# A change to a kernel

A Trainium2 kernel in raw Bass. Each change is traced through the code before it is run; then its result is given, and at the end why.

## The inputs

From the reference program:

~~~python
D_MODEL = 1024
BATCH = 1
SEQ = 1024
DEPTH = 1
BRANCH_WIDTH = D_MODEL // 2
N_BRANCHES = 3
GM_CHUNK = 128
GM_GROUPS = 8
GM_GROUP_DIM = BRANCH_WIDTH // GM_GROUPS
DN_HEADS = 4
DN_HEAD_DIM = BRANCH_WIDTH // DN_HEADS
DN_CHUNK = 64
CONV_WIDTH = 4
SB_HEADS = 8
SB_HEAD_DIM = BRANCH_WIDTH // SB_HEADS
SB_BLOCK = 128
D_FF = 4 * D_MODEL
NORM_EPS = 1e-6
PROJ_SIZES = (BRANCH_WIDTH, BRANCH_WIDTH, BRANCH_WIDTH, BRANCH_WIDTH, BRANCH_WIDTH, BRANCH_WIDTH, DN_HEADS, DN_HEADS, BRANCH_WIDTH, BRANCH_WIDTH, BRANCH_WIDTH, N_BRANCHES * D_MODEL)
P_IN = 9 * BRANCH_WIDTH + 2 * DN_HEADS + N_BRANCHES * D_MODEL
kernel_name = "hybrid_gated_gmlp_deltanet_stickbreaking"
_drawn_inputs = setup_inputs
def setup_inputs(seed: int = 0) -> dict:
    key = jax.random.key(seed)
    ks = jax.random.split(key, 16)
    f32 = jnp.float32
    nrm = lambda k, shp: jax.random.normal(k, shp, f32)
    x = nrm(ks[0], (BATCH, SEQ, D_MODEL))
    norm_g = 1.0 + 0.05 * nrm(ks[1], (DEPTH, 4, D_MODEL))
    w_in = nrm(ks[2], (DEPTH, D_MODEL, P_IN)) * D_MODEL ** -0.5
    b_in = 0.01 * nrm(ks[3], (DEPTH, P_IN))
    sgu_ln_g = 1.0 + 0.05 * nrm(ks[4], (DEPTH, BRANCH_WIDTH))
    sgu_ln_b = 0.01 * nrm(ks[5], (DEPTH, BRANCH_WIDTH))
    w_spatial = nrm(ks[6], (DEPTH, GM_GROUPS, GM_CHUNK, GM_CHUNK)) * GM_CHUNK ** -0.5
    b_spatial = 1.0 + 0.05 * nrm(ks[7], (DEPTH, GM_GROUPS, GM_CHUNK))
    conv_w = nrm(ks[8], (DEPTH, CONV_WIDTH, 3 * BRANCH_WIDTH)) * CONV_WIDTH ** -0.5
    a_log = jnp.log(jax.random.uniform(ks[9], (DEPTH, DN_HEADS), f32, 1.0, 16.0))
    dt = jnp.exp(jax.random.uniform(ks[10], (DEPTH, DN_HEADS), f32, float(np.log(1e-3)), float(np.log(1e-1))))
    dt_bias = dt + jnp.log(-jnp.expm1(-dt))
    dn_norm_g = 1.0 + 0.05 * nrm(ks[11], (DEPTH, DN_HEAD_DIM))
    w_branch = nrm(ks[12], (DEPTH, N_BRANCHES, BRANCH_WIDTH, D_MODEL)) * BRANCH_WIDTH ** -0.5
    w_out = nrm(ks[13], (DEPTH, D_MODEL, D_MODEL)) * D_MODEL ** -0.5
    w_ff1 = nrm(ks[14], (DEPTH, D_MODEL, D_FF)) * D_MODEL ** -0.5
    w_ff2 = nrm(ks[15], (DEPTH, D_FF, D_MODEL)) * D_FF ** -0.5
    return {"x": x, "norm_g": norm_g, "w_in": w_in, "b_in": b_in,
            "sgu_ln_g": sgu_ln_g, "sgu_ln_b": sgu_ln_b, "w_spatial": w_spatial, "b_spatial": b_spatial,
            "conv_w": conv_w, "a_log": a_log, "dt_bias": dt_bias, "dn_norm_g": dn_norm_g,
            "w_branch": w_branch, "w_out": w_out, "w_ff1": w_ff1, "w_ff2": w_ff2}
def setup_inputs(seed=0):
    import zlib
    import numpy as np
    out = dict(_drawn_inputs(seed))
    spreads = {}
    factors = {'b_in': 4.605, 'sgu_ln_g': 4.056, 'sgu_ln_b': 8.0, 'b_spatial': 2.834, 'dn_norm_g': 2.815}
    for name, (base, spread) in spreads.items():
        noise = np.random.default_rng([zlib.crc32(name.encode()), seed]).standard_normal(out[name].shape)
        drawn = base * np.exp(spread * noise) if base else spread * noise
        out[name] = jnp.asarray(drawn.astype(out[name].dtype))
    for name, factor in factors.items():
        out[name] = (out[name] * factor).astype(out[name].dtype)
    return out
~~~

## The kernel

This version passes the check below. Parts that the changes do not touch are left out, as marked.

~~~python
import concourse.bass as bass
from concourse import mybir
from contextlib import ExitStack
import numpy as np
P = 128
D = 1024
S = 1024
KT = D // P
HALF = 512
BW = 512
EPS = 1e-6
NCH = S // P
N_SB = 6
# ... lines 14 to 19 left out
N_PAIRS = 72
# ... lines 21 to 30 left out
N_CONST = C_LEV + N_LEV
V_NORM = 0
V_BIN = V_NORM + 32
V_LNG = V_BIN + 60
# ... lines 35 to 40 left out
V_BSP = V_BBD + 8
N_COLS = V_BSP + 4 * P
def hybrid_decoder_layer(nc, xT, w_stream, w_bd, w_spT, cols_in, consts_in, outT):
    f32, f32r, bf16 = mybir.dt.float32, mybir.dt.float32r, mybir.dt.bfloat16
    ACT, ALU = mybir.ActivationFunctionType, mybir.AluOpType
    ds = bass.ds
# ... lines 47 to 51 left out
    def sb(name, shape, dt=f32):
        return scope[0].enter_context(nc.sbuf_tensor(name, shape, dt))
    def sem(name):
        return top.enter_context(nc.semaphore(name))
    with top:
        consts = sb("consts", [P, N_CONST, P])
        cols = sb("cols", [P, N_COLS])
        ident = consts[:, C_ID, :]
        ones = sb("ones", [P, P])
        eps_tile = sb("eps", [P, 1])
        eps = eps_tile[:]
        up_incl, up_strict, lo_incl = consts[:, C_UPI, :], consts[:, C_UPS, :], consts[:, C_LOI, :]
        w_raw = [sb(f"w_raw{s}", [P, KT * P]) for s in range(2)]
        w_hi = [sb(f"w_hi{s}", [P, KT, P], f32r) for s in range(2)]
        w_lo = [sb(f"w_lo{s}", [P, KT, P], f32r) for s in range(2)]
        act_hi = sb("act_hi", [P, KT, S], f32r)
        act_lo = sb("act_lo", [P, KT, S], f32r)
        bd_g = sb("bd_g", [P, 4, NCH])
        bd_beta = sb("bd_beta", [P, 4, NCH])
        bd_gc = sb("bd_gc", [P, 4, NCH])
        bd_egc = sb("bd_egc", [P, 4, NCH])
        early = ExitStack()
# ... lines 74 to 85 stand in the diff
            bd = sb("bd", [P, NCH, 8])
            bt = [sb(f"bt{s}", [P, 4, NCH]) for s in range(5)]
        scope[0] = ExitStack()
# ... lines 89 to 127 left out
        with scope[0]:
            g_w = sb("g_w", [P, 8, P])
            g_v = sb("g_v", [P, 4, S])
            g_u = sb("g_u", [P, 4, S])
            g_sq = [sb(f"g_sq{s}", [P, HALF]) for s in range(2)]
            g_mean = sb("g_mean", [P, S])
            g_rstd = sb("g_rstd", [P, S])
            g_vt = sb("g_vt", [P, NCH, P])
            g_n = sb("g_n", [P, S])
            g_y = [sb(f"g_y{s}", [P, S]) for s in range(2)]
        early.close()
        scope[0] = ExitStack()
        with scope[0]:
            y_hi = sb("y_hi", [P, 8, S], f32r)
            y_lo = sb("y_lo", [P, 8, S], f32r)
            m_acc = sb("m_acc", [P, 2, S])
# ... lines 144 to 148 left out
        with outer:
            scope[0] = outer
            mixed = sb("mixed", [P, KT, S])
            sum_sq = sb("sum_sq", [P, S])
            scope[0] = ExitStack()
            with scope[0]:
                n_sq = [sb(f"n_sq{s}", [P, S]) for s in range(3)]
                n_rstd = sb("n_rstd", [P, S])
                n_h = [sb(f"n_h{s}", [P, S]) for s in range(4)]
# ... lines 158 to 167 left out
        g_bank = [bank("gemm0"), bank("gemm1")]
        z_bank = [bank("z0"), bank("z1")]
        c_bank = bank("cumsum")
        o_bank = bank("attn_out")
        d_bank = [bank("dn0"), bank("dn1")]
        cum_bank = [c_bank, d_bank[0]]
        s_bank = [z_bank[0], z_bank[1], d_bank[1]]
        ones_set, cols_loaded = sem("ones_set"), sem("cols_loaded")
        loaded = sem("loaded")
        raw_loaded = [sem(f"raw_loaded{s}") for s in range(2)]
        hi_ready = [sem(f"hi_ready{s}") for s in range(2)]
        lo_ready = [sem(f"lo_ready{s}") for s in range(2)]
        blk_done = [sem(f"blk_done{s}") for s in range(2)]
        half_ready = sem("half_ready")
# ... lines 182 to 194 stand in the diff
        w_sq, w_added = sem("w_sq"), sem("w_added")
        dn_loaded, dn_conv, dn_silu, dn_sq = sem("dn_loaded"), sem("dn_conv"), sem("dn_silu"), sem("dn_sq")
        dn_chain = sem("dn_chain")
# ... lines 198 to 219 left out
        x1_ready = [sem(f"x1_ready{q}") for q in ("_even", "_odd")]
# ... lines 221 to 224 left out
        def tile_of(t, k):
            return t[:, ds(k, 1), :].rearrange("p k s -> p (k s)")
        def settle(eng):
            eng.sem_inc(apart, 1)
        def end_phase(eng, k):
            eng.drain().then_inc(phase, 1)
            eng.wait_ge(phase, 5 * k)
        def leave_phase(pe):
            pe.drain().then_inc(phase, 1)
# ... lines 234 to 249 stand in the diff
            t = slice(HALF * hf, HALF * hf + HALF)
            nc.tensor.matmul(g_bank[hf][:], w_hi[s][:, k, :], a_hi[:, k, t], start=(k == 0), stop=False)
            nc.tensor.matmul(g_bank[hf][:], w_hi[s][:, k, :], a_lo[:, k, t], start=False, stop=False)
            last = nc.tensor.matmul(g_bank[hf][:], w_lo[s][:, k, :], a_hi[:, k, t], start=False, stop=(k == KT - 1))
            if k == KT - 1:
                last.then_inc(half_ready if hf == 0 else blk_done[s], 1)
        def product_half(pe, n, s, hf, a_hi, a_lo, fills, ready=None):
            pe.wait_ge(bank_read[hf], 1 + fills)
            for k in range(KT):
                if ready is not None and hf == 0:
                    pe.wait_ge(*ready(k))
                product_step(pe, n, s, hf, k, a_hi, a_lo)
        def wait_half(eng, n, s, hf, halves):
            if hf == 0:
# ... lines 264 to 279 stand in the diff
        def sp_block(sp, n, s):
            load_weights(sp, n + 1, s)
            store_projection(sp, n, s)
        def act_block(act, n, s, func):
            take_projection(act, n, s, 0, func)
            take_projection(act, n, s, 1, func)
            split_hi(act, n + 1, s)
        def pe_block(pe, n, s, a_hi, a_lo, extra):
            for hf in range(2):
                product_half(pe, n, s, hf, a_hi, a_lo, 2 * n + s + extra)
# ... lines 290 to 293 left out
        def split_y_hi(act, p):
            act.wait_ge(y_ld[p // 2], 16)
            nc.scalar.activation(y_upper(p), y_lower(p).bitcast(f32), ACT.Copy).then_inc(yh_ready, 1)
        def split_y_lo(dve, p):
            dve.wait_ge(yh_ready, p + 1)
            nc.vector.tensor_tensor(y_lower(p), y_lower(p).bitcast(f32), y_upper(p).bitcast(f32), ALU.subtract).then_inc(yl_ready, 1)
# ... lines 300 to 324 left out
        def pe_beside(pe, b):
            for step in b.steps():
                blk, r = divmod(step, 16)
                hf, k = divmod(r, 8)
                n, s = b.n0 + blk // 2, blk % 2
                if k == 0:
                    pe.wait_ge(bank_read[hf], 1 + 2 * n + s)
                product_step(pe, n, s, hf, k, act_hi, act_lo)
        def act_beside(act, b):
            for step in b.steps():
                blk, r = divmod(step, 16)
                n, s = b.n0 + blk // 2, blk % 2
                if r == 7:
                    take_projection(act, n, s, 0, b.funcs[blk // 2])
                if r == 15:
                    take_projection(act, n, s, 1, b.funcs[blk // 2])
                    if b.funcs[blk // 2] == ACT.Gelu and s == 1:
                        exp_ln_tables()
                    split_hi(act, n + 1, s)
# ... lines 344 to 387 stand in the diff
                nc.scalar.activation(out[:, HALF * hf:HALF * hf + HALF], d_bank[hf][:], ACT.Ln, scale=scale, bias=eps).then_inc(ln_ready, 1)
            act.wait_ge(ln_ready, 2 * i + 2)
            nc.scalar.activation(out[:], out[:], ACT.Exp, scale=-0.5).then_inc(rstd_ready, 1)
# ... lines 391 to 416 left out
        def add_residual(ve, k):
            ve.wait_ge(n_chain, k + 1)
            ve.wait_ge(x_ld[k // 2], 16)
            ve.tensor_tensor(mixed[:, k, :], mixed[:, k, :], x_fin[:, k, :], ALU.add).then_inc(x1_ready[k % 2], 1)
        def add_output(ve, k):
            ve.wait_ge(n_chain, KT + k + 1)
            ve.wait_ge(x_ld[k // 2], 32)
            ve.tensor_tensor(x_fin[:, k, :], x_fin[:, k, :], mixed[:, k, :], ALU.add).then_inc(out_ready[k % 2], 1)
# ... lines 425 to 441 stand in the diff
                sp.wait_ge(stored[s], 1 + 16 * N_SB)
            end_phase(sp, 1)
            with sp.Fori(0, 4) as i:
# ... lines 445 to 452 left out
            for s in range(2):
                sp.wait_ge(stored[s], 1 + 16 * PAIR_DN)
# ... lines 455 to 474 left out
            for s in range(2):
                sp.wait_ge(stored[s], 1 + 16 * PAIR_SG)
# ... lines 477 to 493 left out
            for s in range(2):
                sp.wait_ge(stored[s], 1 + 16 * PAIR_BR)
            end_phase(sp, 4)
            for i in range(2):
                for q in range(6):
                    n, s = PAIR_BR + 3 * i + q // 2, q % 2
                    load_weights(sp, n + 1, s)
                    for r in range(4):
# ... lines 502 to 504 left out
                        if (i, q) != (0, 0) or r >= 2:
                            sp.wait_ge(bank_read[r % 2], 1 + 2 * PAIR_BR + 12 * i + 2 * q + r // 2)
                            load_gate(sp, i, q, r)
            end_phase(sp, 5)
            for r in range(4):
                sp.dma_start(x_fin[:, 2 * r:2 * r + 2, :], xT[2 * r:2 * r + 2].rearrange("k p s -> p k s")).then_inc(x_ld[r], 16)
# ... lines 511 to 513 left out
            for k in range(KT):
                sp.wait_ge(x1_ready[k % 2], k // 2 + 1)
                sp.dma_start(x1T[k], mixed[:, k, :]).then_inc(x1_st, 16)
            sp.wait_ge(x1_st, 16 * KT)
            end_phase(sp, 6)
            with sp.Fori(PAIR_FF, N_PAIRS - 1) as n:
                for s in range(2):
                    load_weights(sp, n + 1, s)
# ... lines 522 to 524 left out
            for k in range(KT):
                sp.wait_ge(out_ready[k % 2], k // 2 + 1)
                sp.dma_start(outT[k], x_fin[:, k, :]).then_inc(out_st, 16)
            sp.wait_ge(out_st, 16 * KT)
# ... lines 529 to 546 stand in the diff
            nc.scalar.activation(bd_beta[:], bd[:, :, 0:4].rearrange("p n h -> p h n"), ACT.Sigmoid).then_inc(small, 1)
            act.wait_ge(small, 6)
            nc.scalar.activation(bt[2][:], bt[1][:], ACT.Exp).then_inc(small, 1)
            act.wait_ge(small, 7)
            nc.scalar.activation(bt[2][:], bt[2][:], ACT.Ln, bias=1.0).then_inc(small, 1)
            for h in range(4):
                last = nc.scalar.activation(bt[3][:, h, :], cols[:, V_ALOG + h:V_ALOG + h + 1].broadcast_to([P, NCH]), ACT.Exp)
            last.then_inc(small, 1)
            act_block(act, N_SB - 1, 0, ACT.Identity)
            act.wait_ge(small, 12)
            nc.scalar.activation(bt[4][:], bd_gc[:], ACT.Exp).then_inc(small, 1)
# ... lines 558 to 563 left out
            with act.Fori(0, 4) as i:
                b = Beside(PAIR_AT + 2 * i, AT_SLOTS, (ACT.Identity,) * 2)
                act_beside(act, b)
                for hf in range(2):
                    act.wait_ge(at_vt, 2 * i + hf + 1)
                    nc.scalar.activation(a_v[:, 4 * hf:4 * hf + 4, :], z_bank[hf][:].rearrange("p (n c) -> p n c", c=P),
                                         ACT.Copy).then_inc(at_v, 1)
                def copy_z(y):
# ... lines 572 to 574 left out
                    nc.scalar.activation(a_z[y % 4][:, cols_of(y)], s_bank[y % 3][:, cols_of(y)], ACT.Copy, scale=0.125).then_inc(z_read, 1)
                def exp_z(y):
                    e = a_e[y % 3][:, cols_of(y)]
                    act.wait_ge(na_ready, NST * i + y + 1)
                    nc.scalar.activation(e, e, ACT.Exp).then_inc(e_ready, 1)
# ... lines 580 to 691 left out
            for b in range(4):
                for hf in range(2):
# ... lines 694 to 696 left out
                    nc.scalar.activation(g_vt[:, 4 * hf:4 * hf + 4, :], z_bank[hf][:].rearrange("p (n c) -> p n c", c=P), ACT.Copy).then_inc(g_act, 1)
# ... lines 698 to 703 left out
            for i in range(2):
                for q in range(6):
# ... lines 706 to 714 left out
                    if q % 3 == 2:
                        for dd in range(2):
# ... lines 717 to 719 left out
                            nc.scalar.activation(tile_of(act_hi, d), m_acc[:, dd, :], ACT.Copy).then_inc(mh_ready, 1)
            end_phase(act, 5)
            exp_ln_tables()
            with act.Fori(0, 4) as i:
                for s in range(2):
                    n = PAIR_OUT + i
                    for hf in range(2):
                        wait_half(act, n, s, hf, 2 * n + s + HALF_BRANCH)
                        settle(act)
                        nc.scalar.activation(tile_of(mixed, 2 * i + s)[:, HALF * hf:HALF * hf + HALF], g_bank[hf][:], ACT.Copy).then_inc(bank_read[hf], 1)
                    split_hi(act, n + 1, s)
                    act.wait_ge(w_added, 2 * i + s + 1)
                    for hf in range(2):
# ... lines 733 to 743 stand in the diff
                act.wait_ge(f_sqr, count)
                settle(act)
                nc.scalar.activation(tile_of(f_hi, blk)[:, HALF * hf:HALF * hf + HALF], f_t[hf][:], ACT.Copy).then_inc(f_hr, 1)
            def ff_group(g, last=False):
                with act.Fori(0, 4) as i:
                    for s in range(2):
                        n = PAIR_FF + 8 * g + i
                        for hf in range(2):
# ... lines 752 to 754 left out
                            nc.scalar.activation(f_t[hf][:], g_bank[hf][:], ACT.Relu).then_inc(bank_read[hf], 1)
                            ff_hi(2 * i + s, hf, c + 1)
                        split_hi(act, n + 1, s)
                def sum_squares(i, s):
                    for hf in range(2):
                        act.wait_ge(bank_read[hf], 1 + 2 * (PAIR_FF + 8 * g + 4 + i) + s + 1 + MIX_BRANCH)
                        act.wait_ge(w_added, 10 + 4 * i + 2 * s + hf)
                        settle(act)
                        nc.scalar.activation(f_sq[hf][:], tile_of(mixed, 2 * i + s)[:, HALF * hf:HALF * hf + HALF], ACT.Square).then_inc(w_sq, 1)
                with act.Fori(0, 3 if last else 4) as i:
                    for s in range(2):
                        split_hi(act, PAIR_FF + 8 * g + 4 + i + 1, s)
# ... lines 767 to 769 left out
                    for s in range(2):
                        sum_squares(3, s)
            with act.Fori(0, 3) as g:
# ... lines 773 to 788 stand in the diff
            for hf in range(2):
                t = slice(HALF * hf, HALF * hf + HALF)
                for k in range(KT):
                    nc.tensor.matmul(z_bank[hf][:], wbd_parts[:, k, :], act_hi[:, k, t], start=(k == 0), stop=False)
                    last = nc.tensor.matmul(z_bank[hf][:], wbd_parts[:, k, :], act_lo[:, k, t], start=False, stop=(k == KT - 1))
                last.then_inc(bd_mm, 1)
            for s in range(2):
                pe_block(pe, N_SB - 2, s, act_hi, act_lo, 0)
            pe.wait_ge(bdT_ready, 2)
# ... lines 798 to 804 left out
            nc.tensor.matmul(z_bank[1][:, 0:32], up_incl, bd_g[:].rearrange("p h n -> p (h n)"), start=True, stop=True).then_inc(bd_mm, 1)
# ... lines 806 to 980 left out
            for i in range(2):
                for q in range(6):
                    n, s = PAIR_BR + 3 * i + q // 2, q % 2
                    pe.wait_ge(lo_ready[s], n + 1)
                    for r in range(4):
                        dd, hf = divmod(r, 2)
                        t = slice(HALF * hf, HALF * hf + HALF)
                        pe.wait_ge(bank_read[hf], 1 + 2 * PAIR_BR + 12 * i + 2 * q + dd)
                        for k in range(4):
# ... lines 990 to 992 left out
                            nc.tensor.matmul(g_bank[hf][:], w_hi[s][:, kk, :], y_upper(y)[:, t], start=(k == 0), stop=False)
                            nc.tensor.matmul(g_bank[hf][:], w_hi[s][:, kk, :], y_lower(y)[:, t], start=False, stop=False)
                            last = nc.tensor.matmul(g_bank[hf][:], w_lo[s][:, kk, :], y_upper(y)[:, t], start=False, stop=(k == 3))
                        last.then_inc(half_ready if r < 3 else blk_done[s], 1)
            leave_phase(pe)
            with pe.Fori(0, 4) as i:
                for s in range(2):
                    n = PAIR_OUT + i
# ... lines 1001 to 1008 stand in the diff
                    for s in range(2):
# ... lines 1010 to 1016 stand in the diff
                        for hf in range(2):
                            product_half(pe, n, s, hf, f_hi, f_lo, 2 * n + s + MIX_BRANCH,
                                         ready=(lambda k: (f_lr, 1 + 16 * g + 2 * k + 2)) if s == 0 else None)
# ... lines 1020 to 1044 stand in the diff
            dve.wait_ge(small, 4)
            nc.vector.tensor_tensor(bt[0][:], bd[:, :, 4:8].rearrange("p n h -> p h n"),
                                    cols[:, V_DTB:V_DTB + 4, None].broadcast_to([P, 4, NCH]), ALU.add).then_inc(small, 1)
            dve.wait_ge(small, 5)
            nc.vector.scalar_tensor_tensor(bt[1][:], bt[0][:], -1.0, bt[0][:], ALU.mult, ALU.min).then_inc(small, 1)
            dve.wait_ge(small, 9)
# ... lines 1051 to 1062 stand in the diff
                def minus_abs(y):
                    t, z = cols_of(y), a_z[y % 4]
                    dve.wait_ge(z_read, NST * i + y + 1)
                    nc.vector.scalar_tensor_tensor(a_e[y % 3][:, t], z[:, t], -1.0, z[:, t], ALU.mult, ALU.min).then_inc(na_ready, 1)
                def softplus(y):
# ... lines 1068 to 1071 left out
                    nc.vector.scalar_tensor_tensor(a_sp[y % 3][:, t], a_z[y % 4][:, t], 0.0, a_e[y % 3][:, t],
                                                   ALU.max, ALU.add).then_inc(sp_ready, 1)
                def lower_sp(y):
                    t = cols_of(y)
                    dve.wait_ge(sp_hi_ready, NST * i + y + 1)
                    nc.vector.tensor_tensor(a_sp_lo[y % 4][:, t], a_sp[y % 3][:, t], a_sp_hi[y % 4][:, t].bitcast(f32),
                                            ALU.subtract).then_inc(sp_lo_ready, 1)
                def argument(y):
# ... lines 1080 to 1083 left out
                    nc.vector.tensor_tensor(a_A[u][(y // 2) % 2][:, t], a_z[y % 4][:, t], cum_bank[u][:, t], ALU.subtract).then_inc(arg_ready, 1)
# ... lines 1085 to 1199 left out
            for b in range(4):
# ... lines 1201 to 1208 left out
                for hf in range(2):
                    t = slice(HALF * hf, HALF * hf + HALF)
                    dve.wait_ge(g_pe, 10 + 4 * b + 2 + hf + 1)
                    bias = cols[:, None, V_BSP + P * b:V_BSP + P * b + P].broadcast_to([P, 4, P])
# ... lines 1213 to 1219 left out
            for i in range(2):
                for q in range(6):
                    n, s = PAIR_BR + 3 * i + q // 2, q % 2
                    for r in range(4):
                        dd, hf = divmod(r, 2)
                        acc = m_acc[:, dd, HALF * hf:HALF * hf + HALF]
                        if r < 3:
                            dve.wait_ge(half_ready, 2 * PAIR_BR + 18 * i + 3 * q + r + 1)
                        else:
                            dve.wait_ge(blk_done[s], n + 1)
                        uses = 12 * i + 2 * q + dd
                        dve.wait_ge(gate_sig[hf], uses + 1)
                        first = q % 3 == 0
# ... lines 1233 to 1237 left out
                        nc.vector.tensor_tensor(acc if first else m_t[:], g_bank[hf][:], gate[hf][:], ALU.mult).then_inc(bank_read[hf], 1)
                        if not first:
                            dve.wait_ge(bank_read[hf], 1 + 2 * PAIR_BR + uses + 1)
                            nc.vector.tensor_tensor(acc, acc, m_t[:], ALU.add).then_inc(m_added, 1)
# ... lines 1242 to 1245 left out
                    if q % 3 == 2:
                        for dd in range(2):
                            d = 4 * i + 2 * (q // 3) + dd
                            dve.wait_ge(mh_ready, d + 1)
                            nc.vector.tensor_tensor(tile_of(act_lo, d), m_acc[:, dd, :], tile_of(act_hi, d).bitcast(f32), ALU.subtract).then_inc(ml_ready, 1)
            end_phase(dve, 5)
            nc.vector.memset(sum_sq[:], 0.0).then_inc(w_added, 1)
            with dve.Fori(0, 4) as i:
                for s in range(2):
                    split_lo(dve, PAIR_OUT + i + 1, s)
# ... lines 1256 to 1269 stand in the diff
                    for s in range(2):
                        n = PAIR_FF + 8 * g + i
                        for hf in range(2):
                            c = 16 * g + 4 * i + 2 * s + hf
                            t = slice(HALF * hf, HALF * hf + HALF)
                            dve.wait_ge(bank_read[hf], 1 + 2 * n + s + 1 + MIX_BRANCH)
                            nc.vector.tensor_tensor(f_t[hf][:], f_t[hf][:], f_t[hf][:], ALU.mult).then_inc(f_sqr, 1)
                            dve.wait_ge(f_hr, c + 1)
                            nc.vector.tensor_tensor(tile_of(f_lo, 2 * i + s)[:, t], f_t[hf][:], tile_of(f_hi, 2 * i + s)[:, t].bitcast(f32),
                                                    ALU.subtract).then_inc(f_lr, 1)
                        split_lo(dve, n + 1, s)
                def add_pair(i, split):
                    for s in range(2):
                        n = PAIR_FF + 8 * g + 4 + i
                        for hf in range(2):
                            acc = tile_of(mixed, 2 * i + s)[:, HALF * hf:HALF * hf + HALF]
                            wait_half(dve, n, s, hf, 2 * n + s + HALF_BRANCH)
                            if first:
                                nc.vector.tensor_copy(acc, g_bank[hf][:]).then_inc(bank_read[hf], 1)
                            else:
                                nc.vector.tensor_tensor(acc, acc, g_bank[hf][:], ALU.add).then_inc(bank_read[hf], 1)
                        if split:
                            split_lo(dve, n + 1, s)
                        if last:
                            for hf in range(2):
# ... lines 1295 to 1297 left out
                                nc.vector.tensor_tensor(sum_sq[:, t], sum_sq[:, t], f_sq[hf][:], ALU.add).then_inc(w_added, 1)
                if last:
                    nc.vector.memset(sum_sq[:], 0.0).then_inc(w_added, 1)
                with dve.Fori(0, 3 if last else 4) as i:
                    add_pair(i, True)
                if last:
                    add_pair(3, False)
            ff_group(0, first=True)
            with dve.Fori(1, 3) as g:
# ... lines 1307 to 1313 stand in the diff
                if k % 2 == 0:
                    add_output(nc.vector, k)
        @block.gpsimd
# ... lines 1317 to 1324 stand in the diff
                for lev in range(1, N_LEV):
                    for g in range(2):
                        c = slice(4 * g, 4 * g + 4)
# ... lines 1328 to 1331 left out
                        nc.gpsimd.tensor_tensor(d_B[:, c, :], d_at[:, c, :], consts[:, None, C_LEV + lev, :].broadcast_to([P, 4, P]),
                                                ALU.mult).then_inc(dn_b[g], 1)
                    if lev == 1:
                        for g in range(2):
# ... lines 1336 to 1338 left out
                            nc.gpsimd.tensor_tensor(q3, q3, d_eg[:, c, :], ALU.mult).then_inc(dn_q, 1)
            end_phase(pool, 3)
            pool.wait_ge(gw_load, 16)
            nc.gpsimd.tensor_tensor(g_w[:], g_w[:], up_incl[:, None, :].broadcast_to([P, 8, P]), ALU.mult).then_inc(g_masked, 1)
            end_phase(pool, 4)
            end_phase(pool, 5)
# ... lines 1345 to 1351 stand in the diff
                add_output(nc.gpsimd, k)
def kernel(x, norm_g, w_in, b_in, sgu_ln_g, sgu_ln_b, w_spatial, b_spatial, conv_w, a_log, dt_bias, dn_norm_g,
           w_branch, w_out, w_ff1, w_ff2):
# ... lines 1355 to 1376 left out
    w_stream = np.ascontiguousarray(np.concatenate(stream).reshape(N_PAIRS, 2, P, KT * P))
# ... lines 1378 to 1383 left out
    cols = np.concatenate([
# ... lines 1385 to 1390 left out
    consts = np.stack([p == c, p <= c, p < c, p >= c, *levels], axis=1).astype(np.float32)
# ... lines 1392 to 1407 left out
~~~

## The check

Each version is built for the chip and then run in the instruction-level simulator with its race detector on. The run must end, and the outputs must be finite and agree with the reference within bounds. A version can fail by a data race, a semaphore race, a deadlock, NaN or inf, wrong values, a read of memory that it has not written, or a refusal by the build. The simulator fills memory that was never written with NaN and refuses most reads of bytes that still belong to an earlier tile. The race detector takes semaphore waits and drains, with what follows from them, as order. Queue order serves between TensorE's matmuls and transposes, except in the row-tile case below; on another engine it does not order a compute instruction's write after an earlier compute instruction's read, whatever the distance. It also counts as data races, when nothing orders them, two engines on one PSUM bank and 32-partition quadrant, reads included; two matmuls from different row tiles of one tiling mode into one bank and quadrant; and two Pool instructions in which different Q7 cores both read or both write the same 16 partitions, the cores being counted from each operand's start partition. A wait on an engine's compute instruction covers its earlier compute instructions. Most reads of SBUF or PSUM bytes last written under another tensor's name are refused, padding included.

## Change 1, to the kernel above

~~~diff
--- before.py
+++ after.py
@@ -74,12 +74,15 @@
         early.__enter__()
         scope[0] = early
         stage = [sb(f"stage{s}", [P, S]) for s in range(2)]
+        rstd0 = sb("rstd0", [P, S])
         scope[0] = ExitStack()
         with scope[0]:
             x_sb = sb("x_sb", [P, KT, S])
-            sq0 = [sb(f"sq0_{s}", [P, S]) for s in range(3)]
-            rstd0 = sb("rstd0", [P, S])
-            hbuf = [sb(f"hbuf{s}", [P, S]) for s in range(4)]
+            sq0 = [sb(f"sq0_{s}", [P, HALF]) for s in range(3)]
+            sum0 = sb("sum0", [P, S])
+            f_raw = [sb(f"f_raw{s}", [P, KT * P]) for s in range(2)]
+            fw_hi = [sb(f"fw_hi{s}", [P, KT, P], f32r) for s in range(2)]
+            fw_lo = [sb(f"fw_lo{s}", [P, KT, P], f32r) for s in range(2)]
             wbd = sb("wbd", [P, KT, 8])
             wbd_parts = sb("wbd_parts", [P, KT, P], f32r)
             bdT = sb("bdT", [16, S])
@@ -182,13 +185,17 @@
         bank_read = [sem(f"bank_read{s}") for s in range(2)]
         stored = [sem(f"stored{s}") for s in range(2)]
         staged = [sem(f"staged{s}") for s in range(2)]
+        scaled = [sem(f"scaled{s}") for s in range(2)]
         apart = sem("apart")
         phase = sem("phase")
         sq_ready, sq_used, ss_ready = sem("sq_ready"), sem("sq_used"), sem("ss_ready")
         ln_ready, rstd_ready = sem("ln_ready"), sem("rstd_ready")
+        g_loaded = sem("g_loaded")
+        x_hi, x_lo, x_sq, x_sum = sem("x_hi"), sem("x_lo"), sem("x_sq"), sem("x_sum")
+        x_ss, x_ln, x_root = sem("x_ss"), sem("x_ln"), sem("x_root")
         h_ready, hh_ready = sem("h_ready"), sem("hh_ready")
         hl_ready = [sem(f"hl_ready{q}") for q in ("_even", "_odd")]
-        x_in = [sem(f"x_in{r}") for r in range(4)]
+        x_in = [sem(f"x_in{r}") for r in range(8)]
         gw_load, gu_load = sem("gw_load"), sem("gu_load")
         small = sem("small")
         bd_mm, wbd_zero, bdT_ready = sem("bd_mm"), sem("wbd_zero"), sem("bdT_ready")
@@ -234,16 +241,18 @@
         def load_weights(sp, n, s, first=False):
             if not first:
                 sp.wait_ge(lo_ready[s], n)
-            sp.dma_start(w_raw[s][:], w_stream[n, s]).then_inc(raw_loaded[s], 16)
-        def split_hi(act, n, s, first=False):
+            sp.dma_start((f_raw if first else w_raw)[s][:], w_stream[n, s]).then_inc(raw_loaded[s], 16)
+        def split_hi(act, n, s, first=False, free=False):
             act.wait_ge(raw_loaded[s], 16 * n + 16)
-            if not first:
+            if not (first or free):
                 act.wait_ge(blk_done[s], n)
-            nc.scalar.activation(w_hi[s][:], w_raw[s][:].rearrange("p (k c) -> p k c", k=KT), ACT.Copy).then_inc(hi_ready[s], 1)
-        def split_lo(dve, n, s):
+            raw, hi = (f_raw, fw_hi) if first else (w_raw, w_hi)
+            nc.scalar.activation(hi[s][:], raw[s][:].rearrange("p (k c) -> p k c", k=KT), ACT.Copy).then_inc(hi_ready[s], 1)
+        def split_lo(dve, n, s, first=False):
             dve.wait_ge(hi_ready[s], n + 1)
-            nc.vector.tensor_tensor(w_lo[s][:], w_raw[s][:].rearrange("p (k c) -> p k c", k=KT),
-                                    w_hi[s][:].bitcast(f32), ALU.subtract).then_inc(lo_ready[s], 1)
+            raw, hi, lo = (f_raw, fw_hi, fw_lo) if first else (w_raw, w_hi, w_lo)
+            nc.vector.tensor_tensor(lo[s][:], raw[s][:].rearrange("p (k c) -> p k c", k=KT),
+                                    hi[s][:].bitcast(f32), ALU.subtract).then_inc(lo_ready[s], 1)
         def product_step(pe, n, s, hf, k, a_hi, a_lo):
             if hf == 0 and k == 0:
                 pe.wait_ge(lo_ready[s], n + 1)
@@ -264,16 +273,20 @@
                 eng.wait_ge(half_ready, halves + 1)
             else:
                 eng.wait_ge(blk_done[s], n + 1)
+        def scale_projection(dve, n, s, hf, src=None):
+            wait_half(dve, n, s, hf, 2 * n + s)
+            if hf == 0:
+                dve.wait_ge(stored[s], 1 + 16 * n)
+            settle(dve)
+            t = slice(HALF * hf, HALF * hf + HALF)
+            nc.vector.tensor_tensor(stage[s][:, t], g_bank[hf][:], rstd0[:, t], ALU.mult).then_inc(bank_read[hf], 1)
         def take_projection(act, n, s, hf, func):
-            wait_half(act, n, s, hf, 2 * n + s)
-            if hf == 0:
-                act.wait_ge(stored[s], 1 + 16 * n)
+            act.wait_ge(bank_read[hf], 1 + 2 * n + s + 1)
             settle(act)
-            nc.scalar.activation(stage[s][:, HALF * hf:HALF * hf + HALF], g_bank[hf][:], func,
-                                 bias=cols[:, ds(V_BIN + 2 * n + s, 1)]).then_inc(bank_read[hf], 1)
+            t = slice(HALF * hf, HALF * hf + HALF)
+            nc.scalar.activation(stage[s][:, t], stage[s][:, t], func, bias=cols[:, ds(V_BIN + 2 * n + s, 1)]).then_inc(staged[s], 1)
         def store_projection(sp, n, s):
-            sp.wait_ge(bank_read[0], 1 + 2 * n + s + 1)
-            sp.wait_ge(bank_read[1], 1 + 2 * n + s + 1)
+            sp.wait_ge(staged[s], 2 * n + 2)
             sp.dma_start(pT[2 * n + s], stage[s][:]).then_inc(stored[s], 16)
         def exp_ln_tables():
             nc.scalar.preload_act_table_set("natural_log_exp_and_others")
@@ -344,44 +357,46 @@
         def dve_beside(dve, b):
             for step in b.steps():
                 blk, r = divmod(step, 16)
+                n, s = b.n0 + blk // 2, blk % 2
+                if r == 7:
+                    scale_projection(dve, n, s, 0)
                 if r == 15:
-                    split_lo(dve, b.n0 + blk // 2 + 1, blk % 2)
-        def norm_squares(act, i, src, buf, ready, after=lambda k: None):
+                    scale_projection(dve, n, s, 1)
+                    split_lo(dve, n + 1, s)
+        def norm_squares(act, src, buf, ready):
             for k in range(KT):
                 act.wait_ge(*ready(k))
                 if k >= 3:
-                    act.wait_ge(sq_used, 4 * i + k - 2)
-                elif i:
-                    act.wait_ge(ss_ready, i)
+                    act.wait_ge(sq_used, k - 2)
+                else:
+                    act.wait_ge(ss_ready, 1)
                 nc.scalar.activation(buf[k % 3][:], src(k), ACT.Square).then_inc(sq_ready, 1)
-                after(k)
-        def norm_products(pe, i, buf):
-            for hf in range(2):
-                if i:
-                    pe.wait_ge(ln_ready, 2 * i)
+        def norm_products(pe, buf):
+            pe.wait_ge(ln_ready, 2)
             for k in range(KT):
-                pe.wait_ge(sq_ready, 4 * i + k + 1)
+                pe.wait_ge(sq_ready, k + 1)
                 for hf in range(2):
                     last = nc.tensor.matmul(d_bank[hf][:], ones[:], buf[k % 3][:, HALF * hf:HALF * hf + HALF], start=(k == 0), stop=(k == KT - 1))
                 last.then_inc(sq_used if k < KT - 1 else ss_ready, 1)
         def loop_sums(pe, i, added):
             pe.wait_ge(w_added, added)
-            pe.wait_ge(ln_ready, 2 * i)
+            if i:
+                pe.wait_ge(ln_ready, 2 * i)
             for hf in range(2):
                 last = nc.tensor.matmul(d_bank[hf][:], ones[:], sum_sq[:, HALF * hf:HALF * hf + HALF], start=True, stop=True)
             last.then_inc(ss_ready, 1)
-        def lower_part(ve, i, k, buf):
-            ve.wait_ge(hh_ready, KT * min(i, 1) + k + 1)
+        def lower_part(ve, k, buf):
+            ve.wait_ge(hh_ready, k + 1)
             ve.tensor_tensor(act_lo[:, k, :], buf[k % 4][:], act_hi[:, k, :].bitcast(f32), ALU.subtract).then_inc(hl_ready[k % 2], 1)
-        def normalised(dve, i, src, gain, rstd, buf):
+        def normalised(dve, src, gain, rstd, buf):
             for k in range(KT + 1):
                 if k < KT:
                     if k >= 4:
-                        dve.wait_ge(hl_ready[k % 2], 4 * min(i, 1) + k // 2 - 1)
+                        dve.wait_ge(hl_ready[k % 2], k // 2 - 1)
                     nc.vector.scalar_tensor_tensor(buf[k % 4][:], src[:, k, :], cols[:, gain + k:gain + k + 1], rstd[:],
                                                    ALU.mult, ALU.mult).then_inc(h_ready, 1)
                 if k % 2:
-                    lower_part(nc.vector, i, k - 1, buf)
+                    lower_part(nc.vector, k - 1, buf)
         def norm_root(act, i, out, scale=1.0 / D):
             act.wait_ge(ss_ready, i + 1)
             for hf in range(2):
@@ -425,17 +440,24 @@
         block = top.enter_context(nc.Block())
         @block.sync
         def _(sp):
-            for r in range(4):
-                sp.dma_start(x_sb[:, 2 * r:2 * r + 2, :], xT[2 * r:2 * r + 2].rearrange("k p s -> p k s")).then_inc(x_in[r], 16)
-                if r in (1, 2):
-                    load_weights(sp, 0, r - 1, first=True)
-            sp.dma_start(cols[:], cols_in).then_inc(cols_loaded, 16)
+            sp.dma_start(cols[:, 0:V_LNG], cols_in[:, 0:V_LNG]).then_inc(g_loaded, 16)
+            for r in range(8):
+                hf, q = divmod(r, 4)
+                t = slice(HALF * hf, HALF * hf + HALF)
+                sp.dma_start(x_sb[:, 2 * q:2 * q + 2, t], xT[2 * q:2 * q + 2, :, t].rearrange("k p s -> p k s")).then_inc(x_in[r], 16)
+                if r in (0, 1):
+                    load_weights(sp, 0, r, first=True)
+            sp.dma_start(cols[:, V_LNG:], cols_in[:, V_LNG:]).then_inc(cols_loaded, 16)
+            for s in range(2):
+                load_weights(sp, 1, s)
             sp.dma_start(wbd[:], w_bd).then_inc(loaded, 16)
             sp.dma_start(consts[:], consts_in).then_inc(loaded, 16)
             for one in (*bank_read, *stored, dn_yst, w_added, *dn_taken, *y_stored, z_ready, dn_chain, ml_ready, av_read, f_lr):
                 sp.sem_inc(one, 1)
             sp.sem_inc(av_done, 2)
-            with sp.Fori(0, N_SB) as i:
+            for s in range(2):
+                store_projection(sp, 0, s)
+            with sp.Fori(1, N_SB) as i:
                 for s in range(2):
                     sp_block(sp, i, s)
             for s in range(2):
@@ -529,18 +551,41 @@
         @block.scalar
         def _(act):
             exp_ln_tables()
-            norm_squares(act, 0, lambda k: x_sb[:, k, :], sq0, ready=lambda k: (x_in[k // 2], 16),
-                         after=lambda k: split_hi(act, 0, k - 4, first=True) if k in (4, 5) else None)
-            act.wait_ge(ones_set, 2)
-            norm_root(act, 0, rstd0)
-            for k in range(KT):
-                act.wait_ge(h_ready, k + 1)
-                nc.scalar.activation(act_hi[:, k, :], hbuf[k % 4][:], ACT.Copy).then_inc(hh_ready, 1)
+            act.wait_ge(g_loaded, 16)
+            def root0(hf):
+                t = slice(HALF * hf, HALF * hf + HALF)
+                act.wait_ge(x_ss, hf + 1)
+                nc.scalar.activation(rstd0[:, t], d_bank[hf][:], ACT.Ln, scale=1.0 / D, bias=eps).then_inc(x_ln, 1)
+                act.wait_ge(x_ln, hf + 1)
+                nc.scalar.activation(rstd0[:, t], rstd0[:, t], ACT.Exp, scale=-0.5).then_inc(x_root, 1)
+            for hf in range(2):
+                t = slice(HALF * hf, HALF * hf + HALF)
+                for k in range(KT):
+                    act.wait_ge(x_in[4 * hf + k // 2], 16)
+                    nc.scalar.activation(act_hi[:, k, t], x_sb[:, k, t], ACT.Copy, scale=cols[:, V_NORM + k:V_NORM + k + 1]).then_inc(x_hi, 1)
+                    if k == 0:
+                        nc.scalar.activation(sum0[:, t], x_sb[:, k, t], ACT.Square).then_inc(x_sq, 1)
+                    else:
+                        c = 7 * hf + k - 1
+                        if c >= 3:
+                            act.wait_ge(x_sum, c - 2)
+                        nc.scalar.activation(sq0[c % 3][:], x_sb[:, k, t], ACT.Square).then_inc(x_sq, 1)
+                    if hf == 0 and k in (1, 2):
+                        split_hi(act, 0, k - 1, first=True)
+                    if hf and k == 2:
+                        act.wait_ge(ones_set, 2)
+                        root0(0)
+                    if hf and k in (4, 5):
+                        split_hi(act, 1, k - 4, free=True)
+            root0(1)
             act.wait_ge(loaded, 32)
             nc.scalar.activation(wbd_parts[:], ident[:, None, :].broadcast_to([P, KT, P]), ACT.Copy, scale=0.0).then_inc(wbd_zero, 1)
             act.wait_ge(wbd_zero, 1)
             nc.scalar.activation(wbd_parts[:, :, 0:8], wbd[:], ACT.Copy).then_inc(small, 1)
-            with act.Fori(0, N_SB - 1) as i:
+            for hf in range(2):
+                for s in range(2):
+                    take_projection(act, 0, s, hf, ACT.Identity)
+            with act.Fori(1, N_SB - 1) as i:
                 for s in range(2):
                     act_block(act, i, s, ACT.Identity)
             act.wait_ge(small, 3)
@@ -733,11 +778,11 @@
                         act.wait_ge(bank_read[hf], 1 + 2 * n + s + 1 + MIX_BRANCH)
                     settle(act)
                     nc.scalar.activation(n_sq[s][:], tile_of(mixed, 2 * i + s), ACT.Square).then_inc(w_sq, 1)
+            norm_root(act, 0, n_rstd)
+            norm_squares(act, lambda k: mixed[:, k, :], n_sq, ready=lambda k: (x1_ready[k % 2], k // 2 + 1))
             norm_root(act, 1, n_rstd)
-            norm_squares(act, 2, lambda k: mixed[:, k, :], n_sq, ready=lambda k: (x1_ready[k % 2], k // 2 + 1))
-            norm_root(act, 2, n_rstd)
             for k in range(KT):
-                act.wait_ge(h_ready, KT + k + 1)
+                act.wait_ge(h_ready, k + 1)
                 nc.scalar.activation(act_hi[:, k, :], n_h[k % 4][:], ACT.Copy).then_inc(hh_ready, 1)
             end_phase(act, 6)
             def ff_hi(blk, hf, count):
@@ -773,16 +818,37 @@
                 ff_group(g)
             ff_group(3, last=True)
             end_phase(act, 7)
-            norm_root(act, 3, n_rstd)
+            norm_root(act, 2, n_rstd)
         @block.tensor
         def _(pe):
             pe.wait_ge(ones_set, 1)
-            norm_products(pe, 0, sq0)
-            pe.wait_ge(loaded, 32)
+            def sum0_product(hf):
+                t = slice(HALF * hf, HALF * hf + HALF)
+                pe.wait_ge(x_sum, 7 * hf + 7)
+                nc.tensor.matmul(d_bank[hf][:], ones[:], sum0[:, t], start=True, stop=True).then_inc(x_ss, 1)
+            first_banks = (g_bank, z_bank)
             for hf in range(2):
-                product_half(pe, 0, 0, hf, act_hi, act_lo, 0, ready=lambda k: (hl_ready[k % 2], k // 2 + 1))
-            pe_block(pe, 0, 1, act_hi, act_lo, 0)
-            with pe.Fori(1, N_SB - 2) as i:
+                t = slice(HALF * hf, HALF * hf + HALF)
+                for k in range(KT):
+                    pe.wait_ge(x_lo, KT * hf + k + 1)
+                    for s in range(2):
+                        if hf == 0 and k == 0:
+                            pe.wait_ge(lo_ready[s], 1)
+                        o = first_banks[s][hf][:]
+                        nc.tensor.matmul(o, fw_hi[s][:, k, :], act_hi[:, k, t], start=(k == 0), stop=False)
+                        nc.tensor.matmul(o, fw_hi[s][:, k, :], act_lo[:, k, t], start=False, stop=False)
+                        last = nc.tensor.matmul(o, fw_lo[s][:, k, :], act_hi[:, k, t], start=False, stop=(k == KT - 1))
+                        if k == KT - 1:
+                            last.then_inc(half_ready if hf == 0 else blk_done[s], 1)
+                    if hf and k == 2:
+                        sum0_product(0)
+            sum0_product(1)
+            for s in range(2):
+                for hf in range(2):
+                    pe.wait_ge(bank_read[hf], 1 + 2 + s)
+                    for k in range(KT):
+                        product_step(pe, 1, s, hf, k, act_hi, act_lo)
+            with pe.Fori(2, N_SB - 2) as i:
                 for s in range(2):
                     pe_block(pe, i, s, act_hi, act_lo, 0)
             pe.wait_ge(small, 2)
@@ -1001,8 +1067,8 @@
                     for hf in range(2):
                         product_half(pe, n, s, hf, act_hi, act_lo, 2 * n + s + MIX_BRANCH,
                                      ready=(lambda k: (ml_ready, 1 + k + 1)) if s == 0 else None)
-            loop_sums(pe, 1, 10)
-            norm_products(pe, 2, n_sq)
+            loop_sums(pe, 0, 10)
+            norm_products(pe, n_sq)
             leave_phase(pe)
             def ff_group(g):
                 with pe.Fori(0, 4) as i:
@@ -1010,7 +1076,7 @@
                         n = PAIR_FF + 8 * g + i
                         for hf in range(2):
                             product_half(pe, n, s, hf, act_hi, act_lo, 2 * n + s + MIX_BRANCH,
-                                         ready=(lambda k: (hl_ready[k % 2], 4 + k // 2 + 1)) if s == 0 else None)
+                                         ready=(lambda k: (hl_ready[k % 2], k // 2 + 1)) if s == 0 else None)
                 with pe.Fori(0, 4) as i:
                     for s in range(2):
                         n = PAIR_FF + 8 * g + 4 + i
@@ -1020,25 +1086,53 @@
             with pe.Fori(0, 4) as g:
                 ff_group(g)
             leave_phase(pe)
-            loop_sums(pe, 3, 11 + 16)
+            loop_sums(pe, 2, 11 + 16)
         @block.vector
         def _(dve):
-            for s in range(2):
-                split_lo(dve, 0, s)
+            for hf in range(2):
+                t = slice(HALF * hf, HALF * hf + HALF)
+                for k in range(KT):
+                    dve.wait_ge(x_hi, KT * hf + k + 1)
+                    nc.vector.scalar_tensor_tensor(act_lo[:, k, t], x_sb[:, k, t], cols[:, V_NORM + k:V_NORM + k + 1], act_hi[:, k, t].bitcast(f32),
+                                                   ALU.mult, ALU.subtract).then_inc(x_lo, 1)
+                    if k:
+                        c = 7 * hf + k - 1
+                        dve.wait_ge(x_sq, KT * hf + k + 1)
+                        if k >= 2:
+                            dve.wait_ge(x_sum, c)
+                        nc.vector.tensor_tensor(sum0[:, t], sum0[:, t], sq0[c % 3][:], ALU.add).then_inc(x_sum, 1)
+                    if hf == 0 and k in (1, 2):
+                        split_lo(dve, 0, k - 1, first=True)
             dve.wait_ge(cols_loaded, 16)
-            dve.wait_ge(rstd_ready, 1)
-            normalised(dve, 0, x_sb, V_NORM, rstd0, hbuf)
+            def scale_first(hf, s):
+                t = slice(HALF * hf, HALF * hf + HALF)
+                if s == 0:
+                    dve.wait_ge(x_root, hf + 1)
+                if hf == 0:
+                    dve.wait_ge(half_ready, s + 1)
+                else:
+                    dve.wait_ge(blk_done[s], 1)
+                nc.vector.tensor_tensor(stage[s][:, t], (g_bank if s == 0 else z_bank)[hf][:], rstd0[:, t], ALU.mult).then_inc(bank_read[hf], 1)
+            for hf in range(2):
+                split_lo(dve, 1, hf)
+                for s in range(2):
+                    scale_first(hf, s)
             dve.wait_ge(loaded, 32)
             dve.wait_ge(small, 1)
             nc.vector.tensor_tensor(wbd_parts[:, :, 8:16], wbd[:], wbd_parts[:, :, 0:8].bitcast(f32), ALU.subtract).then_inc(small, 1)
-            with dve.Fori(0, N_SB - 2) as i:
+            def dve_block(n, s):
+                for hf in range(2):
+                    scale_projection(dve, n, s, hf)
+                split_lo(dve, n + 1, s)
+            with dve.Fori(1, N_SB - 2) as i:
                 for s in range(2):
-                    split_lo(dve, i + 1, s)
+                    dve_block(i, s)
             for hf in range(2):
+                t = slice(HALF * hf, HALF * hf + HALF)
                 dve.wait_ge(bd_mm, hf + 1)
-                nc.vector.tensor_copy(bdT[:, HALF * hf:HALF * hf + HALF], z_bank[hf][0:16, :]).then_inc(bdT_ready, 1)
+                nc.vector.tensor_tensor(bdT[:, t], z_bank[hf][0:16, :], rstd0[0:16, t], ALU.mult).then_inc(bdT_ready, 1)
             for s in range(2):
-                split_lo(dve, N_SB - 1, s)
+                dve_block(N_SB - 2, s)
             dve.wait_ge(bd_mm, 3)
             nc.vector.tensor_tensor(bd[:], c_bank[:, 0:64].rearrange("p (n c) -> p n c", c=8),
                                     cols[:, None, V_BBD:V_BBD + 8].broadcast_to([P, NCH, 8]), ALU.add).then_inc(small, 1)
@@ -1051,12 +1145,12 @@
             nc.vector.scalar_tensor_tensor(bt[0][:], bt[0][:], 0.0, bt[2][:], ALU.max, ALU.add).then_inc(small, 1)
             dve.wait_ge(small, 10)
             nc.vector.scalar_tensor_tensor(bd_g[:], bt[0][:], -1.0, bt[3][:], ALU.mult, ALU.mult).then_inc(small, 1)
-            split_lo(dve, N_SB, 0)
+            dve_block(N_SB - 1, 0)
             dve.wait_ge(bd_mm, 4)
             nc.vector.tensor_copy(bd_gc[:].rearrange("p h n -> p (h n)"), z_bank[1][:, 0:32]).then_inc(small, 1)
             dve.wait_ge(small, 13)
             nc.vector.tensor_tensor(bd_egc[:], bt[4][:], bd_beta[:], ALU.mult).then_inc(small, 1)
-            split_lo(dve, N_SB, 1)
+            dve_block(N_SB - 1, 1)
             end_phase(dve, 1)
             with dve.Fori(0, 4) as i:
                 b = Beside(PAIR_AT + 2 * i, AT_SLOTS, (ACT.Identity,) * 2)
@@ -1256,14 +1350,14 @@
                     dve.wait_ge(w_sq, 2 * i + s + 1)
                     dve.wait_ge(w_added, 2 * i + s + 2)
                     nc.vector.tensor_tensor(sum_sq[:], sum_sq[:], n_sq[s][:], ALU.add).then_inc(w_added, 1)
-            dve.wait_ge(rstd_ready, 2)
+            dve.wait_ge(rstd_ready, 1)
             for k in range(KT):
                 nc.vector.scalar_tensor_tensor(mixed[:, k, :], mixed[:, k, :], cols[:, V_NORM + 8 + k:V_NORM + 9 + k], n_rstd[:],
                                                ALU.mult, ALU.mult).then_inc(n_chain, 1)
                 if k % 2 == 0:
                     add_residual(nc.vector, k)
-            dve.wait_ge(rstd_ready, 3)
-            normalised(dve, 2, mixed, V_NORM + 16, n_rstd, n_h)
+            dve.wait_ge(rstd_ready, 2)
+            normalised(dve, mixed, V_NORM + 16, n_rstd, n_h)
             end_phase(dve, 6)
             def ff_group(g, first=False, last=False):
                 with dve.Fori(0, 4) as i:
@@ -1307,7 +1401,7 @@
                 ff_group(g)
             ff_group(3, last=True)
             end_phase(dve, 7)
-            dve.wait_ge(rstd_ready, 4)
+            dve.wait_ge(rstd_ready, 3)
             for k in range(KT):
                 nc.vector.scalar_tensor_tensor(mixed[:, k, :], mixed[:, k, :], cols[:, V_NORM + 24 + k:V_NORM + 25 + k], n_rstd[:],
                                                ALU.mult, ALU.mult).then_inc(n_chain, 1)
@@ -1317,8 +1411,6 @@
         def _(pool):
             nc.gpsimd.memset(ones[:], 1.0).then_inc(ones_set, 1)
             nc.gpsimd.memset(eps, EPS).then_inc(ones_set, 1)
-            for k in range(1, KT, 2):
-                lower_part(nc.gpsimd, 0, k, hbuf)
             end_phase(pool, 1)
             end_phase(pool, 2)
             with pool.Fori(0, 4) as i:
@@ -1345,7 +1437,7 @@
             for k in range(1, KT, 2):
                 add_residual(nc.gpsimd, k)
             for k in range(1, KT, 2):
-                lower_part(nc.gpsimd, 2, k, n_h)
+                lower_part(nc.gpsimd, k, n_h)
             end_phase(pool, 6)
             end_phase(pool, 7)
             for k in range(1, KT, 2):
~~~

### Trace

1. The diff, in order.
- Allocation: `rstd0` moves into `early`. `sq0` shrinks to HALF, `hbuf` goes, and `sum0`, `f_raw`, `fw_hi`, `fw_lo` are new.
- Semaphores: `scaled`, `g_loaded` and the `x_*` set are new; `x_in` grows to 8.
- Weight helpers: `first` selects the f_* buffers; `free` drops the `blk_done` wait.
- Projection helpers: DVE `scale_projection` reads `g_bank`, writes `stage` and increments `bank_read`. ACT `take_projection` works in place on `stage` and increments `staged`, which the store waits on.
- `dve_beside` and the norm helpers: scaling is added; the norm counts lose the first norm.
- SP: `cols` is split in two, `x` comes in 8 loads, pair 1 is loaded early, pair 0 is stored outside the loop.
- ACT, PE, DVE starts: rewritten. Pair 0 goes to `g_bank` (s=0) and `z_bank` (s=1), and `scale_first` evacuates it.
- Later blocks: norm indices fall by one, `dve_block` replaces bare splits, Pool's first `lower_part` loop goes.

2. Space. The x scope loses 6 KiB (`sq0`) and 16 KiB (`hbuf`) and gains 4 (`sum0`), 8, 8 and 8: net 6 KiB, with `rstd0` still live there. Other scopes under `early` gain 4 KiB. Their lists are left out, so their totals cannot be formed.

3. Is `cols` read before its load? ACT runs `act.wait_ge(g_loaded, 16)` before the scale reads. `V_BIN` lies below `V_LNG`, so the projection bias is covered too. DVE reads the gains after `x_hi`, which follows that wait. The second part is taken by DVE behind `cols_loaded`, and ACT's `V_ALOG` read follows `small` counts that DVE raises later. Closed.

4. Square sums. k=0 writes `sum0` itself. For k=1, c=0, DVE waits `x_sq` 2, covering `sum0` and `sq0[0]`. k=2: c=1 waits `x_sum` 1. c=3 on ACT waits `x_sum` 1, so add 0 has finished with slot 0. Second half, k=1: c=7, `x_sq` 10, and ACT had waited `x_sum` 5 to refill slot 1. The last add gives 14, which `sum0_product(1)` waits for as 7+7. Closed.

5. Can ACT and PE block each other at `root0(0)`? ACT stops at hf=1, k=2 for `x_ss` 1. PE needs `x_lo` 11 and `x_sum` 7 first. `x_hi` 11 and `x_sq` 11 were already issued, so DVE reaches `x_lo` 11. Pair 1's raw load waits only for `lo_ready[s]` 1, which DVE raises at hf=0, k=1 and k=2. No cycle. The `Ln` result is waited by `x_ln` before `Exp`.

6. Weights. `raw_loaded[0]`: 16 into `f_raw`, 32 into `w_raw`; the second load is issued after `lo_ready[0]` 1, so the counts are ordered. `split_hi(1, free)` writes fresh `w_hi`, since pair 0 uses `fw_hi`. Pair 2 waits `blk_done[s]` 2. The last, pair 6, comes through `dve_block(5, s)`. Closed.

7. Half counts. PE raises `half_ready` to 1 for s=0 and 2 for s=1; `scale_first` waits s+1. Pair 1, s=0 waits 2·1+0+1=3. `blk_done[s]` is 1 after pair 0, then 2. These agree.

8. PSUM. `root0(0)` reads `d_bank[0]`, and PE's other sum goes to `d_bank[1]`: separate banks. Pair 1 writes `g_bank[hf]` after `pe.wait_ge(bank_read[hf], 1 + 2 + s)`, i.e. 3 for s=0, which takes SP's one and both `scale_first` increments. That also covers DVE's `z_bank` reads before the bd products write there. No bank overlap.

9. Who raises `bank_read[hf]` first? SP does `sp.sem_inc(one, 1)` after the pair-1 loads. Earlier, PE's first `product_half` waited `bank_read[hf] >= 1`, placing SP's increment before the matmul and so before every evacuation increment. The new pair-0 loop uses plain matmuls, with waits on `x_lo`, `lo_ready` and `x_sum` only. Is SP's increment still ordered before DVE's?
 `scale_first(0,0)` follows `split_lo(dve, 1, 0)` (`hi_ready[0]` 2, from `raw_loaded[0]` 32), `x_root` 1 and `half_ready` 1. The SP events behind these are DMAs issued before its `sem_inc`; none follows it. `cols_loaded` is likewise earlier. So SP's increment (+1) and DVE's two (d0 for s=0, d1 for s=1) are unordered.

10. Does any wait fall below the total of three? `take_projection(act, 0, 0, 0)` has `act.wait_ge(bank_read[hf], 1 + 2 * n + s + 1)`, which is 2. SP with d0 meets it; so does d0 with d1, if SP is late. d1 waits only for `half_ready` 2 and nothing from ACT's take, so it may come before the wait passes. ACT's earlier `loaded` 32 comes from DMAs issued before the `sem_inc`, so it does not order it. The same holds for hf=1. This is a wait that different increments, from two engines, can meet.

11. Does it spoil data? Either pair contains d0, since d1 follows d0 on DVE, so `stage[0]` would be written. The value is right; what fails is the semaphore rule. The s=1 takes and PE wait for 3, which needs all three, and from pair 1 on every increment follows PE's wait for 3. The ambiguity is confined to two waits, but they are met on every run.

12. `stage` and `staged`. The pair-1 write of `stage[s]` waits `stored[s]` 17: SP's 1 plus pair 0's store, which waited `staged[s]` 2, both ACT halves. SP alone issues both kinds of `stored` increment and in this order, and ACT alone raises `staged` in the printed lines. Whether left-out lines raise it is not visible. Closed as printed.

13. bd section. `bdT` is now scaled by `rstd0[0:16, t]`, after `x_root` was waited; one PSUM operand and one SBUF operand is legal on VectorE per the Trainium skill's PSUM page, which allows at most one PSUM tensor input. `dve_block(4, s)` comes after the `bd_mm` waits; PE runs the bd products before pair 4, so no cycle there. Block (5,0) replaces `split_lo(6,0)`, which already required that block's completion.

14. Later norms. First `loop_sums` has i=0 and skips `ln_ready`. `norm_products` waits `ln_ready` 2; `norm_root` 1 follows `ss_ready` 2; the final one waits `ss_ready` 3, and DVE `rstd_ready` 3. `hl_ready` starts at zero, matching `k // 2 + 1`. Arithmetic: rstd factors out of the projection, so scaling after the product and before the bias is right.

15. Weighing. Values, banks, loads and progress close. The one fault is in steps 9 and 10: with PE's wait on `bank_read >= 1` gone from pair 0, SP's starting increment is concurrent with DVE's, and ACT waits for 2 of 3. It is present in the order on every schedule, though SP's increment is likely early in time and a detector going by actual arrival might let it by. The forecast is a semaphore race.

Verdict before the run: it fails with a semaphore race (chance of passing: 33 in 100).

### Result

The version failed with a semaphore race.

~~~text
SemaphoreRace: Activation (I-775) waits for semaphore $112 bank_read0 >= 2, which can be met by SP (I-70) (incremented it to 1), DVE (I-6192) (incremented it to 2) and also by DVE (I-6192) (incremented it to 2), DVE (I-6194) (incremented it to 3): on hardware the wait may pass after either.
~~~

## Trying a fix

Steps 9 and 10 found this fault. SP (I-70) is the starting `sem_inc` of `bank_read0`; DVE (I-6192) and (I-6194) are the two `scale_first` increments for hf=0. Activation (I-775) is the take that waits for 2. DVE needs an explicit wait for SP on both halves.

~~~diff
--- before.py
+++ after.py
@@ -1109,4 +1109,5 @@
                 if s == 0:
                     dve.wait_ge(x_root, hf + 1)
+                    dve.wait_ge(bank_read[hf], 1)
                 if hf == 0:
                     dve.wait_ge(half_ready, s + 1)
~~~

Only SP's increment can meet the new wait, because DVE's own increments follow it. The take's count of 2 is then SP plus the first DVE increment, and the second comes after both. SP reaches its `sem_inc` once `lo_ready[s]` is 1, which DVE raised earlier, so no cycle arises. No memory is added. The remaining risk is a second fault in the later blocks, whose lines are partly left out. Chance of passing: 83 in 100.

The patched version read memory that it had not written, or went out of bounds.

~~~text
RuntimeError: Attempt to read data for sbuf tensor y1_hi (id: 113) accessed memory that's potentially conflicting with
  - g_y1 (line 53, 
~~~

### A second try, on top of the first

The semaphore race is gone; this second fault was hidden behind it. The message, cut after `line 53,`, says that a read of `y1_hi` met bytes of `g_y1`. Moving `rstd0` into `early` raised the SGU scope by 4 KiB. Its end went from 8 + 64 = 72 to 12 + 64 = 76 KiB above `early`'s base. The next scope starts at that base, with `y_hi`, `y_lo` and `m_acc` filling 72 KiB. `y1_hi`, on a left-out line, likely follows and is filled during the SGU phase, so `g_y1` at 72 to 76 overwrites it. `rstd0` must outlive that phase, and padding the later scope would likely overflow. The SGU scope must give back 4 KiB: `g_sq` can occupy `g_y[1]`, first written likely at b=1, after the squares were summed.

~~~diff
--- before.py
+++ after.py
@@ -133,5 +133,4 @@
             g_v = sb("g_v", [P, 4, S])
             g_u = sb("g_u", [P, 4, S])
-            g_sq = [sb(f"g_sq{s}", [P, HALF]) for s in range(2)]
             g_mean = sb("g_mean", [P, S])
             g_rstd = sb("g_rstd", [P, S])
@@ -139,4 +138,5 @@
             g_n = sb("g_n", [P, S])
             g_y = [sb(f"g_y{s}", [P, S]) for s in range(2)]
+            g_sq = [g_y[1][:, HALF * s:HALF * s + HALF] for s in range(2)]
         early.close()
         scope[0] = ExitStack()
~~~

The SGU scope shrinks to 60 KiB and ends at 72 again, while `g_w`, `g_v` and `g_u` keep their places. DVE's printed wait for `g_pe` 17 at b=1 should cover PE's earlier reads of the squares. The risks are left-out lines: a use of `g_sq` or `g_y[1]` at another time, or an indexing of `g_sq` that a view refuses. A further fault in the last phases is also possible. Chance of passing: 77 in 100.

The patched version passed the check.

The pass confirms the wait on DVE and the 4 KiB returned by the SGU scope; the patched version was not run on a chip. It cures both faults. DVE's first evacuation now waits for SP's increment. "DVE needs an explicit wait" is too strong: PE could wait instead. "must give back 4 KiB" leans on a guessed overflow. `rstd0` must last through the SGU phase but need not outlive it: `early` closes after the SGU scope, and no printed line reads `rstd0` later. The place of `y1_hi`, its fill time and `g_y[1]`'s first use remain guesses at left-out lines.

## Why change 1 failed

The first rule is the check's: a wait that different increments can meet is refused. In the passing kernel pair 0's `product_half` opened with `pe.wait_ge(bank_read[hf], 1 + fills)`, threshold 1, which put SP's increment before every evacuation.

The second rule is that most reads of bytes last written under another tensor's name are refused. Buffers of two scopes that share a base may be in use at once only where their bytes are apart. Before the change the SGU scope ended where `m_acc` ends in the next scope, so whatever lay above was safe from the SGU scope's writes.

By the code a chip would not be harmed by the race. Both pairs contain the first DVE increment, because VectorE is strict FIFO by the Trainium skill's TensorE page, so `stage[0]` is written when ACT reads it. PE's first reuse of `g_bank` waits for 3, which needs all three. The shared bytes are different: there a chip would likely read SGU data as branch data.

The trace in hindsight. Steps 9 and 10 decided the first failure, and step 11 rightly found the stage data intact. Step 15's doubt, that a detector going by actual arrival "might let it by", is settled: the checker listed the alternative although SP's increment came first in the run.

The trace missed the second fault. Step 2 saw that other scopes under `early` gain 4 KiB, but said that their lists are left out, which is wrong for the SGU scope. The list from `g_w` to `g_y` is printed, and so are `y_hi`, `y_lo` and `m_acc`, so the two ends could be compared above a shared base without any grand total. Step 2 asked only whether the scopes fit.

Step 15 is therefore wrong that there is one fault and that values close. Step 12's claim about `staged` rested on printed lines only; the patched version's pass gives no sign against it.

To carry over. When a rewritten first trip drops a wait for a semaphore's starting increment, list every increment that can reach each later threshold and check that each one a wait does not count is ordered after that wait or after the increments that it counts. When a scope grows or is moved up, compare its new end also with buffers of a later scope that may be filled early.
